# A change to a kernel

A Trainium2 kernel in raw Bass. Each change is traced through the code before it is run; then its result is given, and at the end why.

## The inputs

From the reference program:

~~~python
D_MODEL = 1024
BATCH = 1
SEQ = 256
DEPTH = 1
DEC_BATCH = 8
DEC_SEQ = 8
PAST_LEN = 2048
PAGE_SIZE = 128
MIX_W = D_MODEL
SSM_W = MIX_W // 2
SSM_CH = 16
SSM_GROUPS = SSM_W // SSM_CH
SSM_P = 64
N_HEADS = 8
V_DIM = (MIX_W - SSM_W) // N_HEADS
NOPE_DIM = 64
ROPE_DIM = 32
QK_DIM = NOPE_DIM + ROPE_DIM
Q_RANK = D_MODEL // 4
KV_RANK = D_MODEL // 8
D_IN = SSM_W + Q_RANK + KV_RANK + ROPE_DIM
ROPE_BASE = 10000.0
Q_BLOCK = 128
N_GROUPS = 4
EXPERTS_PER_GROUP = 8
N_EXPERTS = N_GROUPS * EXPERTS_PER_GROUP
TOP_K = 2
D_EXPERT = D_MODEL // 4
EPS = 1e-6
DT_MIN = 0.001
DT_MAX = 0.1
kernel_name = 'hymba_s5_mla_hier_moe_step'
~~~

The reference program's inputs, by name, type and shape:

~~~text
x_prompt: float32 [1, 256, 1024]
x_sample: float32 [8, 8, 1024]
cache_ckv: float32 [1, 160, 128, 128]
cache_krope: float32 [1, 160, 128, 32]
state_ssm_re: float32 [1, 8, 32, 64]
state_ssm_im: float32 [1, 8, 32, 64]
page_table: int32 [8, 16]
norm1_g: float32 [1, 1024]
w_in: float32 [1, 1024, 928]
ssm_a_re: float32 [1, 32, 64]
ssm_a_im: float32 [1, 32, 64]
ssm_log_dt: float32 [1, 32]
ssm_b_re: float32 [1, 32, 64, 16]
ssm_b_im: float32 [1, 32, 64, 16]
ssm_c_re: float32 [1, 32, 16, 64]
ssm_c_im: float32 [1, 32, 16, 64]
ssm_d: float32 [1, 512]
ssm_w_glu: float32 [1, 512, 512]
ssm_b_glu: float32 [1, 512]
q_norm_g: float32 [1, 256]
w_uq: float32 [1, 256, 8, 96]
kv_norm_g: float32 [1, 128]
w_uk: float32 [1, 128, 8, 64]
w_uv: float32 [1, 128, 8, 64]
qk_norm_q: float32 [1, 96]
qk_norm_k: float32 [1, 96]
out_norm_ssm: float32 [1, 512]
out_norm_attn: float32 [1, 512]
w_out: float32 [1, 1024, 1024]
norm2_g: float32 [1, 1024]
w_router_group: float32 [1, 1024, 4]
b_router_group: float32 [1, 4]
w_router_expert: float32 [1, 1024, 32]
b_router_expert: float32 [1, 32]
w_gate: float32 [1, 32, 1024, 256]
w_up: float32 [1, 32, 1024, 256]
w_down: float32 [1, 32, 256, 1024]
~~~

## The kernel

This version passes the check below. Parts that the changes do not touch are left out, as marked.

~~~python
import math
from contextlib import ExitStack
import numpy as np
import concourse.bass as bass
from concourse import mybir
ALU = mybir.AluOpType
ACT = mybir.ActivationFunctionType
AX = mybir.AxisListType.X
F32 = mybir.dt.float32
U32 = mybir.dt.uint32
I32 = mybir.dt.int32
P = 128
D = 1024
SEQ = 256
NB, NQ = 8, 8
NS = NB * NQ
T = SEQ + NS
TT = 3
TP = TT * P
KD = D // P
SSM_W, CH, GROUPS, SP = 512, 16, 32, 64
LT = GROUPS * SP // P
H, VD, NOPE, ROPE = 8, 64, 64, 32
HR = ROPE // 2
QK = NOPE + ROPE
QR, KR = 256, 128
ZW = QR + KR + ROPE
DIN = SSM_W + ZW
# ... lines 29 to 31 left out
NG, EG, NE, FE = 4, 8, 32, 256
# ... lines 33 to 51 left out
def shape_constants():
# ... lines 53 to 57 left out
    col("ident")[:] = np.eye(P)
# ... lines 59 to 78 left out
    col("valid")[:] = col("tok") < T
    col("beyond")[:] = np.where(col("tok") < T, 0.0, FAR)
    col("half")[:, 0] = p // SLOTS
    e = np.arange(8)
    col("early8")[:] = (e[None, :] < e[:, None]).reshape(1, 64)
    col("early4")[:] = (e[None, :4] < e[:4, None]).reshape(1, 16)
    col("even")[:] = (p[:, None] // SP) == ((p[None, :] // CH) % 2)
    col("quad")[:] = (p[:, None] // 32) == np.arange(4)[None, :]
    return c
# ... lines 88 to 94 stand in the diff
    ROW[_n] = (_at, _at + _w)
    _at += _w
NROW = _at
class Chain:
    def __init__(self, eng, sem):
# ... lines 100 to 106 left out
    def link(self, ins):
        self.inc(ins)
        self.sync()
        return ins
def build_program(nc, I, O):
    with ExitStack() as ctx:
# ... lines 113 to 115 left out
        def S(name):
            if name not in sems:
                sems[name] = ctx.enter_context(nc.semaphore(name))
            return sems[name]
# ... lines 120 to 125 left out
        xs_dram = nc.dram_tensor("normed_tokens", [T, D], F32).ap()
        lists_dram = nc.dram_tensor("slot_lists", [ROUNDS * SLOTS * NE, 4], F32).ap()
        y2_dram = nc.dram_tensor("expert_rows", [2 * T, D], F32).ap()
# ... lines 129 to 135 left out
        R = sb("region_ssm_then_ring", 18432)
        O1 = sb("region_projection_then_w_out", 8192)
        cst_early = O1[:, 7392:7392 + NCONST - LASTING]
        ident = C("ident")
        QT = sb("region_qT", 3072)
# ... lines 141 to 143 left out
        LP = sb("region_loop", 2560)
        uT = sb("uT", 4 * T)
# ... lines 146 to 149 left out
        vrow = sb("vector_rows", P)
# ... lines 151 to 153 left out
        ckvT = sb("ckv_new_T", TP)
        g_row = sb("gain_rows", KR + 2 * QK)
        par = sb("ssm_params", 16 * 16)
        small = sb("small", 160)
# ... lines 158 to 166 left out
        w_in = R[:, 0:KD * DIN].rearrange("p (k n) -> p k n", k=KD)
        bre, bim = R[:, 0:5120], R[:, 5120:10240]
# ... lines 169 to 178 left out
        qT = QT[:, 0:H * T].rearrange("p (h t) -> p h t", h=H)
# ... lines 180 to 186 left out
        bdr, bdi = LP[:, 0:512], LP[:, 512:1024]
# ... lines 188 to 203 left out
        def bc(ap, dim, n):
            shape = list(ap.shape)
            shape.insert(dim, n)
            return ap.unsqueeze(dim).to_broadcast(shape)
# ... lines 208 to 230 left out
        def gather_unit(pool, slot, b):
            off = bass.IndirectOffsetOnAxis(ap=page_idx[:, slot:slot + 1], axis=0)
            last = limit(pool, far_row, b)
            pool.indirect_dma_start(out=cache[slot], out_offset=None, in_=cache_rows, in_offset=off,
                                    bounds_check=last, oob_is_err=False).then_inc(S(f"pages{slot}"), 16)
            pool.indirect_dma_start(out=cachr[slot], out_offset=None, in_=rope_rows, in_offset=off,
                                    bounds_check=last, oob_is_err=False).then_inc(S(f"pages{slot}"), 16)
# ... lines 238 to 242 left out
        def pool_seq(pool, b, par, gather):
# ... lines 244 to 248 left out
            pool.tensor_tensor(f_4, bre[:, sl], f_sin, ALU.mult).then_inc(S("rotated"), 1)
# ... lines 250 to 308 left out
        def pe_tail(pe, t, par, part):
            if part == 0:
                wait(pe, "max_ready", t, 1)
                wait(pe, "lat_copied", t, 0)
                pe.transpose(ps[MB][:, 0:P], soft[:, 0:P], ident).then_inc(S("max_T"), 1)
# ... lines 314 to 316 left out
            if part == 2:
# ... lines 318 to 325 left out
                pe.matmul(ps[AB][0:NS, KR:KR + 1], ssum, C("ones")[:, 0:1], start=True, stop=True).then_inc(S("values_done"), 1)
            if part == 3:
                wait(pe, "lat_scaled", t, 1)
                pe.transpose(ps[MB][:, 256:384], olat[:, :], ident).then_inc(S("lat_T"), 1)
        def act_seq_(act, b, par, t):
            def copy_latents(g):
                wait(act, "c_transposed", b, g + 1)
                wait(act, "scored", b, 4 * (g - 1))
                act.activation(cT[g % 2], ps[TB][:, :], ACT.Copy).then_inc(S("c_copied"), 1)
            def square(n):
                wait(act, "keys_made", b, n + 1)
                wait(act, "summed", b, n - 1)
                act.activation(sq[n % 2], ps[n % 2][:, :], ACT.Square, scale=QK ** -0.5).then_inc(S("squared"), 1)
# ... lines 339 to 382 left out
        def act_olat(act, t):
            wait(act, "lat_T", t, 1)
            o = olT.rearrange("p (h b q) -> p h b q", h=H, b=NB)[:, :, bass.ds(t, 1), :]
            act.activation(o, ps[MB][:, 256:256 + NS].rearrange("p (h o q) -> p h o q", h=H, o=1), ACT.Copy).then_inc(S("lat_copied"), 1)
# ... lines 387 to 392 left out
        def ve_tail(ve, t, par, part):
            s64 = Ssb[par][0:NS, 1024:1088]
            if part == 0:
                scale_scores(ve, t, 1, par)
                ve.tensor_tensor(v3(s64, H), v3(s_new[0:NS, bass.ds(t * NS, NS)], H),
                                 bc(C("smask", NS)[:, bass.ds(t * NQ, NQ)], 1, H), ALU.add).then_inc(S("tail_dve"), 1)
# ... lines 399 to 402 left out
            if part == 2:
# ... lines 404 to 406 left out
                ve.tensor_scalar(sdiag, ident[0:NS, 0:NS], m64, None, ALU.mult).then_inc(S("diag_ready"), 1)
            if part == 3:
                wait(ve, "max_row", t, 1)
                s = v3(Ssb[par], 17)
                ve.tensor_tensor(s, s, bc(ps[MB][:, 128:128 + NS], 1, 17), ALU.subtract).then_inc(S("centred"), 1)
# ... lines 412 to 414 left out
            if part == 5:
                wait(ve, "values_done", t, 1)
                ve.reciprocal(rl, ps[AB][0:NS, KR:KR + 1]).then_inc(S("tail_dve"), 1)
                ve.wait_ge(S("tail_dve"), t * 3 + 3)
                wait(ve, "lat_T", t, 0)
                ve.tensor_scalar(olat[0:NS, :], ps[AB][0:NS, 0:KR], rl, None, ALU.mult).then_inc(S("lat_scaled"), 1)
        def ve_seq(ve, b, half, par, t):
# ... lines 422 to 432 left out
            def add_rope(u):
# ... lines 434 to 436 left out
                ve.tensor_tensor(ap, ap, bc(kr2[:, :], 2, H), ALU.add).then_inc(S("sums_ready"), 1)
# ... lines 438 to 485 left out
        def ve_states(ve, b):
            tsl = seq_slices(b)[2]
            wait(ve, "products", b, 1)
            ve.tensor_tensor(bre[:, tsl], f_1, f_3, ALU.subtract)
            ve.tensor_tensor(bim[:, tsl], f_t, f_f, ALU.add).then_inc(S("states"), 1)
# ... lines 491 to 494 left out
        def rounds(eng, seq):
            seq(0, 0, 0, None)
            def two_sequences(i):
                seq(i * 2 + 1, i, 1, i * 2)
                seq(i * 2 + 2, i + 1, 0, i * 2 + 1)
            pairs_from(eng, (NB - 2) // 2, two_sequences)
# ... lines 501 to 506 stand in the diff
            post_pool(pool)
        def pe_loop(pe):
            rounds(pe, lambda b, half, par, t: pe_seq(pe, b, half, par, t))
            post_pe(pe)
# ... lines 511 to 530 left out
        qrs = [ckvT[:, 0:256], g_row[:, 0:256]]
# ... lines 532 to 534 left out
        craw = R[:, 10496:11520].rearrange("p (a m e s) -> p a m e s", a=2, m=4, e=2)
        xst = R[:, 11520:12544].rearrange("p (a i e c) -> p a i e c", a=2, i=LT, e=2)
        junk = R[:, 14080:15104]
        rt = [R[:, 12544 + 384 * i:12544 + 384 * (i + 1)] for i in range(4)]
        qr4 = R[:, 14080:15104].rearrange("p (h e d) -> p h e d", h=H, e=4)
        ldt = small[:, 0:2]
        ms1, ms2, msq, msk = small[:, 2:5], small[:, 5:11], small[:, 16:40], small[:, 40:64]
        msA, msS, msH = small[:, 64:67], small[:, 67:70], small[:, 70:73]
        def prm(k):
            return par[:, 16 * k:16 * k + 16]
        (p_dt, p_mag, p_ang, p_k, p_th, p_f, p_sin, p_cos, p_lr, p_li, p_den, p_cr, p_ci, p_a, p_b,
         p_ab) = [prm(k) for k in range(16)]
        def vcol(name):
# ... lines 548 to 558 stand in the diff
        for name, b in order:
            nth[name] = (b, uses[b])
            uses[b] += 1
        pre_uses = list(uses)
        def fill(eng, name):
            b, n = nth[name]
            if n:
                eng.wait_ge(S(f"free{b}"), n)
            return ps[b]
        def filled(ins, name):
            ins.then_inc(S(f"full{nth[name][0]}"), 1)
        def read(eng, name):
            b, n = nth[name]
            eng.wait_ge(S(f"full{b}"), n + 1)
            return ps[b]
        def was_read(ins, name):
            return ins.then_inc(S(f"free{nth[name][0]}"), 1)
        def used(eng, name):
            b, n = nth[name]
            eng.wait_ge(S(f"free{b}"), n + 1)
# ... lines 579 to 616 left out
        first, second, routed, where, prod = rv(96), rv(96), rv(96), rv(96), rv(96)
# ... lines 618 to 632 left out
        def load_expert(sp, r, e, eh, s):
            sl = bass.ds(e, 1)
            need(sp, "gate_up_done", r * NE + e - 1)
            for a, name in enumerate(("w_gate", "w_up")):
                sp.dma_start(ring[s][:, 2048 * a:2048 * (a + 1)].rearrange("p (h x) -> p h x", h=2),
                             I[name][0][sl].rearrange("e (h p c) f -> (e p) h (c f)", h=2, c=4)).then_inc(S(f"gate_up_loaded{s}"), 16)
            need(sp, "down_done", r * NE + e - 1)
            sp.dma_start(ring[s][:, 4096:6144].rearrange("p (j n) -> p j n", j=2),
                         I["w_down"][0][sl].rearrange("e (j p) n -> (e p) j n", j=2)).then_inc(S(f"down_loaded{s}"), 16)
# ... lines 642 to 648 left out
        def post_sync(sp):
            wait(sp, "scored", NB - 1, 16)
            wait(sp, "summed", NB - 1, 16)
            sp.dma_start(w_glu, I["ssm_w_glu"][0].rearrange("(k p) n -> p k n", p=P)).then_inc(S("w_glu_loaded"), 16)
            wait(sp, "values_done", NB - 1, 1)
            sp.dma_start(g2row, I["norm2_g"].to_broadcast([P, D])).then_inc(S("g2_loaded"), 16)
            with nc.allow_non_contiguous_dma(reason="router weights"):
                used(sp, "y3")
                sp.dma_start(w_r[:, :].rearrange("p (k n) -> p k n", k=KD)[:, :, 0:NG],
                             I["w_router_group"][0].rearrange("(k p) n -> p k n", p=P)).then_inc(S("router_loaded"), 16)
                sp.dma_start(w_r[:, :].rearrange("p (k n) -> p k n", k=KD)[:, :, NG:],
                             I["w_router_expert"][0].rearrange("(k p) n -> p k n", p=P)).then_inc(S("router_loaded"), 16)
                sp.dma_start(b_r[:, 0:NG], I["b_router_group"].to_broadcast([P, NG])).then_inc(S("router_loaded"), 16)
                sp.dma_start(b_r[:, NG:], I["b_router_expert"].to_broadcast([P, NE])).then_inc(S("router_loaded"), 16)
            used(sp, "hf0")
            used(sp, "hf1")
            for a, (pn, sn) in enumerate((("re_p", "re_s"), ("im_p", "im_s"))):
                sp.dma_start(O[pn].rearrange("o (i e) p -> (o i) (e p)", e=2), hstates[0:LT, 256 * a:256 * a + P]).then_inc(S("outputs_stored"), 16)
# ... lines 667 to 693 left out
            for i in range(TT):
                n = P if i < 2 else NS
                for a in range(2):
                    sp.dma_start(R[0:n, 3072 * a + i * D:3072 * a + (i + 1) * D],
                                 y2_dram[a * T + i * P:a * T + i * P + n, :]).then_inc(S(f"rows{i}_back"), 16)
# ... lines 699 to 705 left out
        def post_pool(pool):
            wait(pool, "centred", NB - 1, 1)
            wait(pool, "values_done", NB - 1, 1)
            pool.memset(soT[:, :, T:TP], 0.0).then_inc(S("post_pads"), 1)
            used(pool, "s7")
            pool.memset(sqT[:, :, T:TP], 0.0).then_inc(S("post_pads"), 1)
# ... lines 712 to 734 left out
            def gather(r, e, eh, s):
# ... lines 736 to 738 left out
                last = limit(pool, 2 * T - 1, r * NE + e)
                pool.indirect_dma_start(out=Xg[s], out_offset=None, in_=xs_halves,
                                        in_offset=bass.IndirectOffsetOnAxis(ap=gsi[:, s:s + 1], axis=0),
                                        bounds_check=last, oob_is_err=False).then_inc(S(f"tokens{s}"), 16)
            def scatter(r, e, eh, s):
# ... lines 744 to 748 left out
                last = limit(pool, 4 * T - 1, r * NE + e)
                pool.indirect_dma_start(out=y2_halves, out_offset=bass.IndirectOffsetOnAxis(ap=gsi[:, 2 + s:3 + s], axis=0),
                                        in_=Yo[s], in_offset=None, bounds_check=last, oob_is_err=False).then_inc(S(f"scattered{s}"), 16)
# ... lines 752 to 769 left out
            pool.memset(small[0:1, 150:151], 0.0).then_inc(S("moe_done"), 1)
        def post_pe(pe):
# ... lines 772 to 820 left out
            for h in range(H):
# ... lines 822 to 825 left out
                v0, v1 = v[:, h * VD:(h + 1) * VD], v[:, 512 + h * VD:512 + (h + 1) * VD]
# ... lines 827 to 844 left out
            def out_proj(i, a):
                src, k0, n0 = (soT, 0, 512 * a) if a < 2 else (attT, 4, 512 * (a - 2))
# ... lines 847 to 919 left out
            def h_T(r, e, eh, s):
                pe.wait_ge(S("act_ready"), r * NE + e + 1)
                need(pe, "h_copied", r * NE + e)
                pe.transpose(ps[4][:, 0:P], hS, ident).then_inc(S("h_T"), 1)
# ... lines 924 to 955 left out
        def post_act(act):
            st = chain(act, "act_steps")
            def rsqrt(ap, src, scale):
                st.link(act.activation(ap, src, ACT.Ln, bias=EPS, scale=scale))
                return act.activation(ap, ap, ACT.Exp, scale=-0.5)
            wait(act, "states", NB - 1, 1)
            for a, src in enumerate((bre, bim)):
                last = v3(src, LT)[:, :, SEQ:T].rearrange("p i (b q) -> p b i q", b=NB)[:, :, :, NQ - 1]
                act.activation(v3(hlast[:, a * P:(a + 1) * P], NB), last, ACT.Copy).then_inc(S("last_states"), 1)
# ... lines 965 to 977 left out
            for h in range(H):
# ... lines 979 to 982 left out
                if h == 3:
                    act.wait_ge(S("glu_out"), 1)
                    used(act, "s7")
                    act.activation(sqT[:, :, 0:T], v3(yT, 4), ACT.Square, scale=0.25).then_inc(S("ssm_squared"), 1)
# ... lines 987 to 994 left out
            rsqrt(msA, msA, 1.0).then_inc(S("rs_att_ready"), 1)
# ... lines 996 to 998 left out
            for i in range(TT):
                act.wait_ge(S("h_ready"), i + 1)
                st.link(act.activation(junk_h, x[:, i * D:(i + 1) * D], ACT.Square, scale=1 / 32, accum_out=msH[:, i:i + 1]))
                rsqrt(msH[:, i:i + 1], msH[:, i:i + 1], 1.0).then_inc(S("rs2_ready"), 1)
# ... lines 1003 to 1008 left out
            def x_copy(r, e, s):
                act.wait_ge(S("x_T"), r * NE + e + 1)
                need(act, "gate_up_done", r * NE + e - 1)
                act.activation(XgT[s], ps[s][:, :], ACT.Copy).then_inc(S("x_copied"), 1)
# ... lines 1013 to 1016 left out
            def y_copy(r, e, eh, s):
                act.wait_ge(S("down_done"), r * NE + e + 1)
                need(act, f"scattered{s}", (r * (NE // 2) + eh) * 16)
                act.activation(Yo[s], ps[5 + s][:, :], ACT.Copy).then_inc(S("y_copied"), 1)
# ... lines 1021 to 1038 left out
        def post_ve(ve):
# ... lines 1040 to 1076 left out
            tt(soT[:, :, 0:T], v3(yT, 4), bc(gain4, 2, T), ALU.mult).then_inc(S("so_ready"), 1)
# ... lines 1078 to 1160 left out
            tt(v3(routed, TT), v3(routed, TT), bc(C("valid"), 2, NE), ALU.mult).then_inc(S("routed_ready"), 1)
# ... lines 1162 to 1173 left out
            tt(v3(tgi[:, :], 2), v3(tgt, 2), bc(C("beyond"), 1, 2), ALU.add).then_inc(S("list_rows_ready"), 1)
# ... lines 1175 to 1226 left out
        def _(sp):
            sp.dma_start(x[:, 0:D], I["x_prompt"][0, 0:P, :]).then_inc(S("x0_loaded"), 16)
            sp.dma_start(x[:, D:2 * D], I["x_prompt"][0, P:2 * P, :]).then_inc(S("x1_loaded"), 16)
            sp.dma_start(x[0:NS, 2 * D:3 * D], I["x_sample"].rearrange("b t d -> (b t) d")).then_inc(S("x2_loaded"), 16)
            sp.dma_start(cst[:, :], I["shape_constants"][:, 0:LASTING]).then_inc(S("constants_loaded"), 16)
            sp.dma_start(cst_early, I["shape_constants"][:, LASTING:]).then_inc(S("constants_loaded"), 16)
            with nc.allow_non_contiguous_dma(reason="small tables"):
                sp.dma_start(ldt[0:LT, :], I["ssm_log_dt"].rearrange("o (i e) -> (o i) e", e=2)).then_inc(S("log_dt_loaded"), 16)
                sp.dma_start(pgt[0:UP, :], I["page_table"].rearrange("b (h g) -> g (b h)", g=UP)).then_inc(S("pages_loaded"), 16)
# ... lines 1236 to 1241 stand in the diff
            for a, name in enumerate(("state_ssm_re", "state_ssm_im")):
                sp.dma_start(sraw[:, a * P:(a + 1) * P],
                             I[name].rearrange("o b (i e) p -> (o b i) (e p)", e=2)).then_inc(S("rows_loaded"), 16)
            for k0 in (0, 4):
                sp.dma_start(w_in[:, k0:k0 + 4, :],
                             I["w_in"][0, k0 * P:(k0 + 4) * P, :].rearrange("(k p) n -> p k n", p=P)).then_inc(S("w_in_loaded"), 16)
            with nc.allow_non_contiguous_dma(reason="64-byte rows of the input matrices"):
                for a, name in enumerate(("ssm_b_re", "ssm_b_im")):
                    sp.dma_start(braw[:, a], I[name].rearrange("o (i e) p c -> (o e p) i c", e=2)).then_inc(S("b_loaded"), 16)
                for a, name in enumerate(("ssm_c_re", "ssm_c_im")):
                    for e in range(2):
                        sp.dma_start(craw[:, a, :, e, :],
                                     I[name].rearrange("o (m g) c p -> (o g c) m p", m=4)).then_inc(S("c_loaded"), 16)
            sp.dma_start(g_row[:, 0:KR], I["kv_norm_g"].to_broadcast([P, KR])).then_inc(S("gains_loaded"), 16)
            sp.dma_start(g_row[:, KR:KR + QK], I["qk_norm_q"].to_broadcast([P, QK])).then_inc(S("gains_loaded"), 16)
            sp.dma_start(g_row[:, KR + QK:], I["qk_norm_k"].to_broadcast([P, QK])).then_inc(S("gains_loaded"), 16)
            sp.dma_start(w_uq[:, :, :], I["w_uq"][0].rearrange("(k p) h d -> p k (h d)", p=P)).then_inc(S("w_uq_loaded"), 16)
            sp.dma_start(w_uk[:, :], I["w_uk"][0].rearrange("r h d -> r (h d)")).then_inc(S("w_kv_loaded"), 16)
            sp.dma_start(w_uv[:, :], I["w_uv"][0].rearrange("r h d -> r (h d)")).then_inc(S("w_kv_loaded"), 16)
            sp.dma_start(lists_dram, I["empty_lists"]).then_inc(S("lists_emptied"), 16)
            sp.wait_ge(S("latents_ready"), 2)
            for i in range(2):
                sp.dma_start(O["ckv_p"][0, i], ckvn[:, i * KR:(i + 1) * KR]).then_inc(S("outputs_stored"), 16)
                sp.dma_start(O["kr_p"][0, i], krn[:, i * ROPE:(i + 1) * ROPE]).then_inc(S("outputs_stored"), 16)
            sp.dma_start(O["ckv_s"].rearrange("o b t r -> (o b t) r"), ckvn[0:NS, 2 * KR:]).then_inc(S("outputs_stored"), 16)
# ... lines 1267 to 1270 left out
            sp.dma_start(w_out, I["w_out"][0].rearrange("(k p) n -> p k n", p=P)).then_inc(S("w_out_loaded"), 16)
            post_sync(sp)
        @block.gpsimd
        def _(pool):
# ... lines 1275 to 1284 left out
            pool.memset(vrow[NS:P, :], 0.0).then_inc(S("pads_set"), 1)
            pool.wait_ge(S("pads_set"), 6)
            pool.wait_ge(S("page_rows_ready"), 1)
            for u in range(4):
                gather_unit(pool, u, 0)
            pool_loop(pool)
# ... lines 1291 to 1297 stand in the diff
            pe.transpose(b[:, 128:256], sraw[:, 0:P], ident)
            filled(pe.transpose(b[:, 256:384], sraw[:, P:2 * P], ident), "vec")
            for i in range(TT):
                pe.wait_ge(S("xn_ready"), i + 1)
                for g in range(2):
                    b = fill(pe, f"xT{2 * i + g}")
                    for k in range(4):
                        c = i * D + (4 * g + k) * P
                        ins = pe.transpose(b[:, k * P:(k + 1) * P], xn[:, c:c + P], ident)
                    filled(ins, f"xT{2 * i + g}")
# ... lines 1308 to 1336 stand in the diff
                for m in range(4):
# ... lines 1338 to 1343 stand in the diff
                for i in range(TT):
                    ins = pe.transpose(b[:, i * P:(i + 1) * P], cqn[:, i, k * P:(k + 1) * P], ident)
                filled(ins, f"cq{k}")
            pe.wait_ge(S("latents_ready"), 2)
            b = fill(pe, "ckvT")
# ... lines 1349 to 1354 stand in the diff
            for i in range(TT):
                for g, (lo, hi) in enumerate(((0, 512), (512, 768))):
                    b = fill(pe, f"q{i}{g}")
                    for k in range(2):
                        ins = pe.matmul(b[:, 0:hi - lo], cqT[:, k, i * P:(i + 1) * P], w_uq[:, k, lo:hi],
                                        start=(k == 0), stop=(k == 1))
                    filled(ins, f"q{i}{g}")
            pe.wait_ge(S("w_kv_loaded"), 32)
            used(pe, "ckvT")
            for i in range(TT):
                b = fill(pe, f"k{i}")
                filled(pe.matmul(b[:, :], ckvT[:, i * P:(i + 1) * P], w_uk[:, :], start=True, stop=True), f"k{i}")
# ... lines 1367 to 1382 stand in the diff
                    b = fill(pe, f"{what}{h}")
                    for i in range(TT):
                        ins = pe.transpose(b[0:QK, i * P:(i + 1) * P], src[:, i, h, :], ident)
                    filled(ins, f"{what}{h}")
            for g in range(2):
                b = fill(pe, f"uk{g}")
                for h in range(4):
                    c = (4 * g + h) * NOPE
                    ins = pe.transpose(b[0:NOPE, h * P:(h + 1) * P], w_uk[:, c:c + NOPE], ident)
                filled(ins, f"uk{g}")
            b = fill(pe, "qr")
            pe.wait_ge(S("q_rope_spread"), 1)
            for h in range(H):
                ins = pe.transpose(b[:, h * NS:(h + 1) * NS], qr4[0:NS, h].rearrange("p e d -> p (e d)"), ident[0:NS, 0:NS])
            filled(ins, "qr")
            used(pe, "uk1")
            used(pe, "uk0")
            for h in range(H):
                used(pe, f"qT{h}")
                used(pe, f"kT{h}")
            b = fill(pe, "qa")
            for h in range(H):
                ins = pe.matmul(b[:, h * NS:(h + 1) * NS], w_ukT[0:NOPE, h, :], qT[0:NOPE, h, SEQ:T], start=True, stop=True)
            filled(ins, "qa")
            b = fill(pe, "sn")
            for h in range(H):
                ins = pe.matmul(b[0:NS, h * NS:(h + 1) * NS], kT[0:QK, h, SEQ:T], qT[0:QK, h, SEQ:T], start=True, stop=True)
            filled(ins, "sn")
# ... lines 1411 to 1414 left out
        def _(act):
            st = chain(act, "act_steps")
            def rsqrt(ap, scale=1.0):
                st.link(act.activation(ap, ap, ACT.Ln, bias=EPS, scale=scale))
                return act.activation(ap, ap, ACT.Exp, scale=-0.5)
# ... lines 1420 to 1423 left out
            rsqrt(ms1).then_inc(S("rs1_ready"), 1)
            used(act, "vec")
            act.activation(p_dt, vcol("log_dt"), ACT.Exp).then_inc(S("pole_exps_ready"), 1)
# ... lines 1427 to 1431 left out
            for m in range(4):
                b = read(act, f"u{m}")
                was_read(act.activation(uT[:, m * T:(m + 1) * T], b[:, 0:T], ACT.Copy), f"u{m}")
            for i in range(TT):
                b = read(act, f"z{i}")
                was_read(act.activation(z[:, i, :], b[:, 0:ZW], ACT.Copy), f"z{i}")
                used(act, f"z{i}")
                st.inc(act.activation(junk[:, 0:QR], z[:, i, 0:QR], ACT.Square, scale=1 / 16, accum_out=ms2[:, i:i + 1]))
                st.inc(act.activation(junk[:, QR:QR + KR], z[:, i, QR:QR + KR], ACT.Square, scale=KR ** -0.5,
# ... lines 1441 to 1446 stand in the diff
                    o = O1[:, i * 768 + lo:i * 768 + hi]
                    was_read(act.activation(o, b[:, 0:hi - lo], ACT.Copy), f"q{i}{g}")
            for i in range(TT):
                b = read(act, f"k{i}")
                was_read(act.activation(kk[:, i, :, 0:NOPE], v3(b[:, :], H), ACT.Copy), f"k{i}")
            for i in range(2):
                b = read(act, f"v{i}")
                was_read(act.activation(v[:, i * 512:(i + 1) * 512], b[:, :], ACT.Copy), f"v{i}")
            act.wait_ge(S("q_rotated"), 1)
            act.activation(QT[:, 0:2304], O1[:, 0:2304], ACT.Square, scale=QK ** -0.5).then_inc(S("qk_squared"), 1)
            act.wait_ge(S("k_filled"), 1)
# ... lines 1458 to 1471 stand in the diff
            act_loop(act)
        @block.vector
        def _(ve):
            st = chain(ve, "dve_steps")
            ve.wait_ge(S("log_dt_loaded"), 16)
            ve.tensor_copy(v3(vrow[0:LT, :], 2), bc(ldt[0:LT, :], 2, SP)).then_inc(S("log_dt_spread"), 1)
# ... lines 1478 to 1483 left out
            b = read(ve, "vec")
            st.inc(ve.tensor_copy(st0[:, :], b[:, 128:384]))
            was_read(ve.tensor_copy(vec[:, :], b[:, 0:NROW]), "vec")
            used(ve, "vec")
            for i in range(6):
                b = read(ve, f"xT{i}")
                k0, t0 = 4 * (i % 2), (i // 2) * P
                was_read(ve.tensor_tensor(nT[:, k0:k0 + 4, t0:t0 + P], v3(b[:, :], 4),
                                          bc(vcol("norm1_g")[:, k0:k0 + 4], 2, P), ALU.mult), f"xT{i}")
            b = read(ve, "page")
            was_read(ve.tensor_scalar(page_all[:, :], b[:, 0:16], float(PAGE // RUN), C("pgrow"), ALU.mult, ALU.add), "page")
            used(ve, "page")
            ve.tensor_copy(page_idx[:, :], page_all[:, 0:4]).then_inc(S("page_rows_ready"), 1)
            ar, ai = vcol("ssm_a_re"), vcol("ssm_a_im")
# ... lines 1498 to 1530 left out
            t = [v3(rt[i][:, 0:256], LT) for i in range(4)]
            crb, cib = bc(p_cr, 2, CH), bc(p_ci, 2, CH)
            st.inc(ve.tensor_tensor(t[0], crb, braw[:, 0], ALU.mult))
            st.inc(ve.tensor_tensor(t[1], cib, braw[:, 1], ALU.mult))
            st.inc(ve.tensor_tensor(t[2], crb, braw[:, 1], ALU.mult))
            st.inc(ve.tensor_tensor(t[3], cib, braw[:, 0], ALU.mult))
            st.sync()
            for e in range(2):
# ... lines 1539 to 1544 stand in the diff
            b = read(ve, "ct0")
            was_read(ve.tensor_tensor(v3(CT[:, 0:512], 4), v3(b[:, :], 4), bc(C("even"), 1, 4), ALU.mult), "ct0")
# ... lines 1547 to 1552 stand in the diff
                ve.tensor_scalar(cqn[:, i, :], z[:, i, 0:QR], ms2[:, i:i + 1], None, ALU.mult).then_inc(S("cq_ready"), 1)
            for i in range(TT):
                ins = ve.scalar_tensor_tensor(out=ckvn[:, i * KR:(i + 1) * KR], in0=z[:, i, QR:QR + KR],
                                              scalar=ms2[:, 3 + i:4 + i], in1=g_row[:, 0:KR], op0=ALU.mult, op1=ALU.mult)
                if i < 2:
# ... lines 1558 to 1565 left out
                st.sync()
                st.inc(ve.tensor_tensor(out1, t[0], t[1], ALU.subtract))
                ve.tensor_tensor(out2, t[2], t[3], ALU.add).then_inc(sem, 1)
            kr3 = v3(krn[:, :], TT)
            zr = z[:, :, QR + KR:ZW]
# ... lines 1571 to 1586 stand in the diff
            t = [r.rearrange("p (i h d) -> p i h d", i=TT, h=H) for r in rt]
            rotate(q[:, :, :, NOPE:NOPE + HR], q[:, :, :, NOPE + HR:], bc(cos3, 2, H), bc(sin3, 2, H), t,
                   q[:, :, :, NOPE:NOPE + HR], q[:, :, :, NOPE + HR:], S("q_rotated"))
            ve.tensor_copy(kk[:, :, :, NOPE:], bc(kr3, 2, H)).then_inc(S("k_filled"), 1)
            ve.wait_ge(S("qk_squared"), 1)
            ve.tensor_reduce(msq, v3(QT[:, 0:2304], 24), AX, ALU.add).then_inc(S("qk_sums_ready"), 1)
            ve.wait_ge(S("qk_squared"), 2)
# ... lines 1594 to 1608 stand in the diff
            for name, dst, rows in (("qr", qrp, P), ("qa", qa, P), ("sn", s_new, NS)):
                b = read(ve, name)
                o = dst[0:rows, :].rearrange("p (b h t) -> p h b t", b=NB, h=H)
                was_read(ve.tensor_copy(o, b[0:rows, :].rearrange("p (h b t) -> p h b t", h=H, b=NB)), name)
            ve_loop(ve)
_INS = ["x_prompt", "x_sample", "cache_ckv", "cache_krope", "state_ssm_re", "state_ssm_im", "page_table", "norm1_g",
        "w_in", "ssm_a_re", "ssm_a_im", "ssm_log_dt", "ssm_b_re", "ssm_b_im", "ssm_c_re", "ssm_c_im", "ssm_d",
        "ssm_w_glu", "ssm_b_glu", "q_norm_g", "w_uq", "kv_norm_g", "w_uk", "w_uv", "qk_norm_q", "qk_norm_k",
        "out_norm_ssm", "out_norm_attn", "w_out", "norm2_g", "w_router_group", "b_router_group", "w_router_expert",
        "b_router_expert", "w_gate", "w_up", "w_down"]
_OUTS = [("y_p", (1, SEQ, D)), ("y_s", (NB, NQ, D)), ("ckv_p", (1, 1, SEQ // PAGE, PAGE, KR)),
         ("kr_p", (1, 1, SEQ // PAGE, PAGE, ROPE)), ("re_p", (1, 1, GROUPS, SP)), ("im_p", (1, 1, GROUPS, SP)),
         ("ckv_s", (1, NB, NQ, KR)), ("kr_s", (1, NB, NQ, ROPE)), ("re_s", (1, NB, GROUPS, SP)), ("im_s", (1, NB, GROUPS, SP))]
# ... lines 1622 to 1628 left out
def kernel(**inputs):
# ... lines 1630 to 1634 left out
    arrays, I, O = {}, {}, {}
    for name in _INS:
        a = _np.ascontiguousarray(inputs[name])
        arrays[f"in_{name}"] = a
        I[name] = nc.dram_tensor(f"in_{name}", a.shape, _mybir.dt.from_np(a.dtype), kind="ExternalInput").ap()
    a = shape_constants()
    arrays["in_shape_constants"] = a
    I["shape_constants"] = nc.dram_tensor("in_shape_constants", a.shape, _mybir.dt.from_np(a.dtype), kind="ExternalInput").ap()
    a = empty_lists()
    arrays["in_empty_lists"] = a
    I["empty_lists"] = nc.dram_tensor("in_empty_lists", a.shape, _mybir.dt.from_np(a.dtype), kind="ExternalInput").ap()
    for name, shape in _OUTS:
        O[name] = nc.dram_tensor(f"out_{name}", shape, F32, kind="ExternalOutput").ap()
# ... lines 1648 to 1650 left out
~~~

## The check

Each version is built for the chip and then run in the instruction-level simulator with its race detector on. The run must end, and the outputs must be finite and agree with the reference within bounds. A version can fail by a data race, a semaphore race, a deadlock, NaN or inf, wrong values, a read of memory that it has not written, or a refusal by the build. The simulator fills memory that was never written with NaN and refuses most reads of bytes that still belong to an earlier tile.

## Change 1, to the kernel above

~~~diff
--- before.py
+++ after.py
@@ -88,7 +88,8 @@
 def empty_lists():
     return np.full((ROUNDS * SLOTS * NE, 4), FAR, np.float32)
 _ROWS = [("log_dt", 16), ("norm1_g", 8), ("ssm_d", 4), ("ssm_b_glu", 4), ("q_norm_g", 2), ("out_norm_ssm", 4),
-         ("out_norm_attn", 4), ("ssm_a_re", 16), ("ssm_a_im", 16)]
+         ("out_norm_attn", 4), ("ssm_a_re", 16), ("ssm_a_im", 16),
+         ("qk_norm_q", 1), ("qk_norm_k", 1)]
 ROW = {}
 _at = 0
 for _n, _w in _ROWS:
@@ -501,6 +502,7 @@
             seq(NB - 1, NB // 2 - 1, 1, NB - 2)
         def pool_loop(pool):
             pool.wait_ge(S("pole_exps_ready"), 2)
+            used(pool, "bu30")
             used(pool, "bu31")
             used(pool, "qr")
             rounds(pool, lambda b, half, par, t: pool_seq(pool, b, par, t is not None and not (isinstance(b, int) and b == NB - 1)))
@@ -548,11 +550,15 @@
             a, b = ROW[name]
             return vec[:, a:b]
         order = [("vec", 6), ("xT0", 0), ("xT1", 1), ("xT2", 2), ("xT3", 3), ("xT4", 4), ("xT5", 5),
-                 ("page", 7), ("ct0", 6), ("u0", 0), ("u1", 1), ("u2", 2), ("u3", 3),
-                 ("z0", 4), ("z1", 5), ("z2", 7), ("ct1", 6), ("bd0", 0), ("bd1", 1), ("cq0", 2), ("cq1", 3),
-                 ("ckvT", 4), ("q00", 5), ("q01", 6), ("q10", 7), ("q11", 0), ("q20", 1), ("q21", 2),
-                 ("k0", 3), ("k1", 4), ("k2", 5), ("v0", 6), ("v1", 7)]
-        order += [(f"bu{i}", i % 8) for i in range(2 * LT)]
+                 ("page", 7), ("u0", 0), ("u1", 1), ("u2", 2), ("u3", 3), ("ct0", 6), ("ct1", 7),
+                 ("z0", 4), ("z1", 5), ("z2", 0), ("bd0", 1), ("bd1", 2)]
+        def bu_groups(m):
+            return [f"bu{2 * (4 * m + j) + a}" for a in range(2) for j in range(4)]
+        order += [(name, n) for n, name in enumerate(bu_groups(0))]
+        order += [("cq0", 2), ("cq1", 3), ("ckvT", 4)]
+        order += [(name, n) for m in range(1, 4) for n, name in enumerate(bu_groups(m))]
+        order += [("q00", 5), ("q01", 6), ("q10", 7), ("q11", 0), ("q20", 1), ("q21", 2),
+                  ("k0", 3), ("k1", 4), ("k2", 5), ("v0", 6), ("v1", 7)]
         order += [(f"qT{h}", h) for h in range(8)] + [(f"kT{h}", h) for h in range(8)]
         order += [("uk0", 0), ("uk1", 1), ("qr", 2), ("qa", 3), ("sn", 4)]
         nth, uses = {}, [0] * 8
@@ -1236,6 +1242,10 @@
             for name in ("norm1_g", "ssm_d", "ssm_b_glu", "q_norm_g", "out_norm_ssm", "out_norm_attn"):
                 a, b = ROW[name]
                 sp.dma_start(vrow[a:b, :], I[name].rearrange("o (r p) -> (o r) p", p=P)).then_inc(S("rows_loaded"), 16)
+            for name in ("qk_norm_q", "qk_norm_k"):
+                a, b = ROW[name]
+                sp.dma_start(vrow[a:b, 0:QK], I[name]).then_inc(S("rows_loaded"), 16)
+                sp.dma_start(vrow[a:b, QK:P], I[name][:, 0:P - QK]).then_inc(S("rows_loaded"), 16)
             for name in ("ssm_a_re", "ssm_a_im"):
                 a, b = ROW[name]
                 sp.dma_start(vrow[a:b, :], I[name].rearrange("o (i e) p -> (o i) (e p)", e=2)).then_inc(S("rows_loaded"), 16)
@@ -1291,7 +1301,7 @@
         @block.tensor
         def _(pe):
             pe.wait_ge(S("constants_loaded"), 32)
-            pe.wait_ge(S("rows_loaded"), 16 * 10)
+            pe.wait_ge(S("rows_loaded"), 16 * 14)
             pe.wait_ge(S("log_dt_spread"), 1)
             b = fill(pe, "vec")
             pe.transpose(b[:, 0:NROW], vrow[0:NROW, :], ident[0:NROW, 0:NROW])
@@ -1308,29 +1318,28 @@
             pe.wait_ge(S("page_table_ready"), 1)
             b = fill(pe, "page")
             filled(pe.matmul(b[:, 0:16], C("pgsel", UP), pgf[0:UP, 0:16], start=True, stop=True), "page")
-            pe.wait_ge(S("c_loaded"), 64)
-            def c_transposes(a):
-                b = fill(pe, f"ct{a}")
-                for m in range(4):
-                    ins = pe.transpose(b[:, m * P:(m + 1) * P], craw[:, a, m].rearrange("p e s -> p (e s)"), ident)
-                filled(ins, f"ct{a}")
-            c_transposes(0)
-            pe.wait_ge(S("w_in_loaded"), 32)
             for i in range(6):
                 used(pe, f"xT{i}")
             for m in range(4):
                 b = fill(pe, f"u{m}")
                 for k in range(KD):
+                    if m == 0 and k % 4 == 0:
+                        pe.wait_ge(S("w_in_loaded"), 16 * (k // 4 + 1))
                     ins = pe.matmul(b[:, 0:T], w_in[:, k, m * P:(m + 1) * P], nT[:, k, 0:T],
                                     start=(k == 0), stop=(k == KD - 1))
                 filled(ins, f"u{m}")
+            pe.wait_ge(S("c_loaded"), 64)
+            for a in range(2):
+                b = fill(pe, f"ct{a}")
+                for m in range(4):
+                    ins = pe.transpose(b[:, m * P:(m + 1) * P], craw[:, a, m].rearrange("p e s -> p (e s)"), ident)
+                filled(ins, f"ct{a}")
             for i in range(TT):
                 b = fill(pe, f"z{i}")
                 for k in range(KD):
                     ins = pe.matmul(b[:, 0:ZW], nT[:, k, i * P:(i + 1) * P], w_in[:, k, SSM_W:DIN],
                                     start=(k == 0), stop=(k == KD - 1))
                 filled(ins, f"z{i}")
-            c_transposes(1)
             pe.wait_ge(S("b_spread"), 4)
             for a in range(2):
                 b = fill(pe, f"bd{a}")
@@ -1338,6 +1347,16 @@
                     ins = pe.transpose(b[:, m * P:(m + 1) * P],
                                        xst[:, a, 4 * m:4 * m + 4].rearrange("p i e c -> p (i e c)"), ident)
                 filled(ins, f"bd{a}")
+            used(pe, "bd0")
+            used(pe, "bd1")
+            used(pe, "u3")
+            def input_products(m):
+                for n, name in enumerate(bu_groups(m)):
+                    bd, j = (bdr, bdi)[n // 4], 32 * (n % 4)
+                    b = fill(pe, name)
+                    filled(pe.matmul(b[:, 0:T], bd[j:j + 32, m * P:(m + 1) * P], uT[j:j + 32, m * T:(m + 1) * T],
+                                     start=True, stop=True), name)
+            input_products(0)
             pe.wait_ge(S("cq_ready"), 3)
             for k in range(2):
                 b = fill(pe, f"cq{k}")
@@ -1349,6 +1368,8 @@
             for i in range(TT):
                 ins = pe.transpose(b[:, i * P:(i + 1) * P], ckvn[:, i * KR:(i + 1) * KR], ident)
             filled(ins, "ckvT")
+            for m in range(1, 4):
+                input_products(m)
             used(pe, "cq0")
             used(pe, "cq1")
             pe.wait_ge(S("w_uq_loaded"), 16)
@@ -1367,16 +1388,6 @@
             for i in range(2):
                 b = fill(pe, f"v{i}")
                 filled(pe.matmul(b[:, :], ckvT[:, i * P:(i + 1) * P], w_uv[:, :], start=True, stop=True), f"v{i}")
-            used(pe, "bd0")
-            used(pe, "bd1")
-            used(pe, "u3")
-            for i in range(LT):
-                m, j = i // 4, 32 * (i % 4)
-                for a, bd in enumerate((bdr, bdi)):
-                    name = f"bu{2 * i + a}"
-                    b = fill(pe, name)
-                    filled(pe.matmul(b[:, 0:T], bd[j:j + 32, m * P:(m + 1) * P], uT[j:j + 32, m * T:(m + 1) * T],
-                                     start=True, stop=True), name)
             for what, src, ready in (("qT", q, "q_ready"), ("kT", kk, "k_ready")):
                 pe.wait_ge(S(ready), 1)
                 for h in range(H):
@@ -1441,6 +1452,9 @@
                                       accum_out=ms2[:, 3 + i:4 + i]))
                 st.sync()
             rsqrt(ms2).then_inc(S("rs_latent_ready"), 1)
+            for i in range(LT):
+                b = read(act, f"bu{2 * i}")
+                was_read(act.activation(bre[:, i * T:(i + 1) * T], b[:, 0:T], ACT.Copy), f"bu{2 * i}")
             for i in range(TT):
                 for g, (lo, hi) in enumerate(((0, 512), (512, 768))):
                     b = read(act, f"q{i}{g}")
@@ -1458,14 +1472,8 @@
             for i in range(TT):
                 used(act, f"k{i}")
             act.activation(KT[:, 0:2304], O1[:, 2304:4608], ACT.Square, scale=QK ** -0.5).then_inc(S("qk_squared"), 1)
-            act.wait_ge(S("qk_sums_ready"), 1)
-            rsqrt(msq).then_inc(S("rs_qk_ready"), 1)
             act.wait_ge(S("qk_sums_ready"), 2)
-            rsqrt(msk).then_inc(S("rs_qk_ready"), 1)
-            for i in range(LT):
-                for a, dst in enumerate((bre, bim)):
-                    b = read(act, f"bu{2 * i + a}")
-                    was_read(act.activation(dst[:, i * T:(i + 1) * T], b[:, 0:T], ACT.Copy), f"bu{2 * i + a}")
+            rsqrt(small[:, 16:64]).then_inc(S("rs_qk_ready"), 1)
             for h in range(H):
                 b = read(act, f"kT{h}")
                 was_read(act.activation(kT[0:QK, h, :], b[0:QK, 0:T], ACT.Copy), f"kT{h}")
@@ -1539,6 +1547,9 @@
                 r = slice(64 * e, 64 * e + 64)
                 ve.tensor_tensor(xst[r, 0, :, e, :], t[0][r], t[1][r], ALU.subtract).then_inc(S("b_spread"), 1)
                 ve.tensor_tensor(xst[r, 1, :, e, :], t[2][r], t[3][r], ALU.add).then_inc(S("b_spread"), 1)
+            for a, dst in ((0, bdr), (1, bdi)):
+                b = read(ve, f"bd{a}")
+                was_read(ve.tensor_copy(dst, b[:, :]), f"bd{a}")
             for a in range(2):
                 s = v3(st0[:, a * P:(a + 1) * P], NB)
                 st.inc(ve.tensor_tensor(s, s, bc(p_mag, 1, NB), ALU.mult))
@@ -1547,6 +1558,11 @@
             b = read(ve, "ct1")
             was_read(ve.scalar_tensor_tensor(out=v3(CT[:, 512:1024], 4), in0=v3(b[:, :], 4), scalar=-1.0,
                                              in1=bc(C("even"), 1, 4), op0=ALU.mult, op1=ALU.mult), "ct1")
+            def input_copies(first, last):
+                for i in range(4 * first, 4 * last):
+                    b = read(ve, f"bu{2 * i + 1}")
+                    was_read(ve.tensor_copy(bim[:, i * T:(i + 1) * T], b[:, 0:T]), f"bu{2 * i + 1}")
+            input_copies(0, 1)
             ve.wait_ge(S("rs_latent_ready"), 1)
             ve.wait_ge(S("gains_loaded"), 48)
             for i in range(TT):
@@ -1571,16 +1587,15 @@
             ve.wait_ge(S("b_spread"), 4)
             rotate(zr[:, :, 0:HR], zr[:, :, HR:ROPE], cos3, sin3, [v3(r[:, 0:TT * HR], TT) for r in rt],
                    kr3[:, :, 0:HR], kr3[:, :, HR:], S("latents_ready"))
-            st.link(ve.scalar_tensor_tensor(out=g_row[:, KR:KR + QK], in0=g_row[:, KR:KR + QK], scalar=QK ** -0.5,
-                                            in1=g_row[:, KR + QK:], op0=ALU.mult, op1=ALU.mult))
-            for a, dst in ((0, bdr), (1, bdi)):
-                b = read(ve, f"bd{a}")
-                was_read(ve.tensor_copy(dst, b[:, :]), f"bd{a}")
+            for o, gq, gk in ((g_row[:, KR:KR + QK], g_row[:, KR:KR + QK], g_row[:, KR + QK:]),
+                              (vcol("qk_norm_q"), vcol("qk_norm_q"), vcol("qk_norm_k"))):
+                st.link(ve.scalar_tensor_tensor(out=o, in0=gq, scalar=QK ** -0.5, in1=gk, op0=ALU.mult, op1=ALU.mult))
             for k in range(2):
                 b = read(ve, f"cq{k}")
                 was_read(ve.tensor_scalar(cqT[:, k, :], b[:, 0:TP], vcol("q_norm_g")[:, k:k + 1], None, ALU.mult), f"cq{k}")
             b = read(ve, "ckvT")
             was_read(ve.tensor_copy(ckvT[:, :], b[:, 0:TP]), "ckvT")
+            input_copies(1, 4)
             for i in range(TT):
                 used(ve, f"q{i}1")
             ve.wait_ge(S("latents_ready"), 2)
@@ -1594,15 +1609,16 @@
             ve.tensor_reduce(msk, v3(KT[:, 0:2304], 24), AX, ALU.add).then_inc(S("qk_sums_ready"), 1)
             ve.wait_ge(S("rs_qk_ready"), 1)
             qf, kf = v3(O1[:, 0:2304], 24), v3(O1[:, 2304:4608], 24)
-            st.link(ve.tensor_tensor(qf, qf, bc(msq, 2, QK), ALU.mult))
-            ve.tensor_tensor(qf, qf, bc(g_row[:, KR:KR + QK], 1, 24), ALU.mult).then_inc(S("q_ready"), 1)
-            ve.wait_ge(S("rs_qk_ready"), 2)
+            ve.tensor_tensor(qf, qf, bc(msq, 2, QK), ALU.mult).then_inc(S("q_ready"), 1)
+            ve.wait_ge(S("q_ready"), 1)
+            rope_gain = g_row[0:NS, KR + NOPE:KR + QK]
+            for e in range(4):
+                ins = ve.tensor_tensor(qr4[0:NS, :, e], q[0:NS, 2, :, NOPE:], bc(rope_gain, 1, H), ALU.mult)
+            ins.then_inc(S("q_rope_spread"), 1)
             ve.tensor_tensor(kf, kf, bc(msk, 2, QK), ALU.mult).then_inc(S("k_ready"), 1)
-            ve.wait_ge(S("q_ready"), 1)
-            ve.tensor_copy(qr4[0:NS], bc(q[0:NS, 2, :, NOPE:], 2, 4)).then_inc(S("q_rope_spread"), 1)
             for h in range(H):
                 b = read(ve, f"qT{h}")
-                was_read(ve.tensor_copy(qT[0:QK, h, :], b[0:QK, 0:T]), f"qT{h}")
+                was_read(ve.tensor_scalar(qT[0:QK, h, :], b[0:QK, 0:T], vcol("qk_norm_q")[0:QK], None, ALU.mult), f"qT{h}")
             for g in range(2):
                 b = read(ve, f"uk{g}")
                 was_read(ve.tensor_copy(w_ukT[0:NOPE, 4 * g:4 * g + 4, :], v3(b[0:NOPE, :], 4)), f"uk{g}")
~~~

### Trace

1. The diff, in order.
- `_ROWS`: two one-row entries, so NROW goes from 74 to 76.
- `pool_loop`: adds `used(pool, "bu30")`.
- `order`: banks reassigned, bu groups moved before q/k/v.
- sync: four more DMAs on `rows_loaded`.
- tensor: waits for 16*14; the `w_in_loaded` wait is split inside u0; ct0, ct1, bd and bu are moved.
- scalar: copies only the even bu into `bre`, earlier; one rsqrt covers `small[:, 16:64]`.
- vector: copies `bdr`/`bdi` earlier and the odd bu into `bim`; gain product also made in `vec` columns; q gain applied at the qT copy and in `qr4`.

2. Vector rows. Widths 16+8+4+4+2+4+4+16+16 = 74; the new rows are 74 and 75. Each takes `vrow[a:b, 0:96]` from the gain and `vrow[a:b, 96:128]` from its first 32 values, so all 128 columns are written. DMAs: 6 + 4 + 2 + 2 = 14, matching 16*14 = 224. The transpose output `b[:, 0:76]` stays below column 128. The pool memset of `vrow[NS:P, :]` touches rows 64 to 127, which already held rows 64 to 73 of `ssm_a_im`; its guarding lines are left out. The size of `vec` is also left out; its copy uses NROW.

3. Bank order against PE order. PE fills vec, xT, page, u0-3, ct0, ct1, z0-2, bd0, bd1, bu m=0, cq0, cq1, ckvT, bu m=1..3, q, k, v. The list has the same order. Middle trip m=0: bu0 in bank 0 after z2 (ACT frees), bu2 in bank 1 after bd0 (VE), bu4 in bank 2 after bd1, bu6 in bank 3 after u3, bu1 in bank 4 after z0, bu3 in bank 5 after z1, bu5 in bank 6 after ct0, bu7 in bank 7 after ct1. Each `fill` waits for all earlier frees of its bank.

4. Can the reader queues deadlock? VE reads bd0, bd1, ct0, ct1, bu1/3/5/7, then waits `rs_latent_ready`; ACT posts that right after z2, before any bu. VE then makes cqn and latents; PE fills cq0 (bank 2, after ACT's bu4), cq1 (bank 3, after bu6), ckvT (bank 4, after VE's bu1). VE reads those, then bu9 onward. Bank 2 for bu12 needs cq0, bank 3 for bu14 needs cq1, bank 4 for bu9 needs ckvT: all read before VE reaches `input_copies(1, 4)`. Last group m=3: bu30 is bank 3, bu31 bank 7. Then q00 in bank 5 follows bu27. No cycle appears.

5. Name and slice pairing. `bu_groups(m)[n]` has a = n//4 and j = n%4; the matmul uses `(bdr, bdi)[n // 4]` and `32 * (n % 4)`. ACT takes `bu{2 * i}` to `bre`, VE `bu{2 * i + 1}` to `bim`. The pairs agree. The pool now waits for bu30 and bu31 because two engines write; both are the last copies on in-order queues.

6. Reuse of R. `w_in` spans R[0:7424], `bre` R[0:5120], `bim` R[5120:10240]. Both early copies wait for a bu bank to be full; PE issued the z matmuls before it, and the Trainium skill (TensorE: Matmul & The Clock Gate) says matmuls complete in program order. So `w_in` is dead by then. `craw` at 10496, `rt` at 12544 and `junk` at 14080 lie outside. The places of nT, cqn, cqT and braw are left out.

7. Gains. `vcol("qk_norm_q")` becomes q*k*QK^-0.5 per partition, chained with `st.link`; `[0:QK]` gives a [96,1] scalar beside one PSUM input, which is legal for VE. `rope_gain` is columns 64..95 of the product in `g_row`, [64,32] broadcast to [64,8,32]; `qr4[0:NS, :, e]` has the same shape. VE waits for `q_ready` before reading q. The fourth e posts `q_rope_spread`, on an in-order queue. The values equal the old ones.

8. Merged rsqrt. ACT does both Squares before `wait_ge(S("qk_sums_ready"), 2)`; VE needs only those Squares for both reduces. `small[:, 16:64]` is exactly msq plus msk. VE's one remaining printed wait on `rs_qk_ready` is for 1. Consistent.

9. The split `w_in_loaded` wait. The writers are `for k0 in (0, 4): sp.dma_start(w_in[:, k0:k0 + 4, :], ...).then_inc(S("w_in_loaded"), 16)`: two DMAs issued one after the other with no wait between, both adding 16. The old wait was for 32, the sum, met only by both. Now u0 waits for 16 at k = 0 and 32 at k = 4. Can 16 be met other than by the first DMA? The Trainium skill (DMA: Bandwidth & Descriptors) says a DMA raises its semaphore through engines finishing independently, and that two DMAs in flight on one semaphore can fill each other's count. For example, 12 engines of the first plus 4 increments of the second give 16 while parts of k 0..3 are still landing.

10. Does anything else order the first half before u0? The preceding waits are `used(pe, "xT0".."xT5")`, `rows_loaded`, `constants_loaded`, page: none concerns `w_in`. Same-queue issue gives no completion order by that page. The kernel's own x tiles use separate semaphores `x0_loaded`, `x1_loaded`, `x2_loaded` for staged waits. So the wait at 16 is ambiguous between the two increments, and the matmul's read of `w_in[:, 0..3]` rests on it.

11. Weighing. Banks, gains and queue order close where printed. The wait for 16 on a semaphore shared by two in-flight DMAs is present on every schedule and comes early. It should be reported as a semaphore race, with a plain data race on `w_in` as its other face.

Verdict before the run: it fails with a semaphore race (chance of passing: 10 in 100).

### Result

The version failed with a semaphore race.

~~~text
SemaphoreRace: PE (I-1088) waits for semaphore $107 w_in_loaded >= 16, which can be met by SP (I-73) (incremented it to 16) and also by SP (I-74) (incremented it to 32): on hardware the wait may pass after either.
~~~

## Trying a fix

Steps 9 and 10 found it: PE I-1088 is the k = 0 wait for `w_in_loaded` >= 16, and SP I-73 and I-74 are the two `w_in` loads. Each half needs its own semaphore, which keeps the split wait; no other printed wait has this slip.

~~~diff
--- before.py
+++ after.py
@@ -1255,5 +1255,5 @@
             for k0 in (0, 4):
                 sp.dma_start(w_in[:, k0:k0 + 4, :],
-                             I["w_in"][0, k0 * P:(k0 + 4) * P, :].rearrange("(k p) n -> p k n", p=P)).then_inc(S("w_in_loaded"), 16)
+                             I["w_in"][0, k0 * P:(k0 + 4) * P, :].rearrange("(k p) n -> p k n", p=P)).then_inc(S(f"w_in{k0 // 4}_loaded"), 16)
             with nc.allow_non_contiguous_dma(reason="64-byte rows of the input matrices"):
                 for a, name in enumerate(("ssm_b_re", "ssm_b_im")):
@@ -1325,5 +1325,5 @@
                 for k in range(KD):
                     if m == 0 and k % 4 == 0:
-                        pe.wait_ge(S("w_in_loaded"), 16 * (k // 4 + 1))
+                        pe.wait_ge(S(f"w_in{k // 4}_loaded"), 16)
                     ins = pe.matmul(b[:, 0:T], w_in[:, k, m * P:(m + 1) * P], nT[:, k, 0:T],
                                     start=(k == 0), stop=(k == KD - 1))
~~~

`w_in0_loaded` is raised only by the k0 = 0 load and `w_in1_loaded` only by the k0 = 4 load, so each count of 16 means that its half has landed before u0 reads it. The patch adds one semaphore, and a left-out wait on `w_in_loaded` would now never pass, though none is likely. The larger risk is a data race from the early `bre` and `bim` copies over buffers whose places are left out. Chance of passing: 77 in 100.

The patched version passed the check.

The run confirms that one semaphore per `w_in` half ends the message and that no second fault shows in the check; it was not run on a chip. The patch cures the fault and gives up nothing of the change: u0 still starts on the first half. It costs one more semaphore. The left-out wait and the data race that the forecast feared did not show.

## Why change 1 failed

An increment that a wait did not count, but that can fill in for one that it counted, is safe only when it is ordered after the wait or after the increments that the wait counted. The check applies this rule, and the second load's increment was ordered after neither. Before the change, one wait for 32 counted both loads in full, so their order did not matter.

A chip can be harmed too: the matmuls for k = 0 to 3 could read parts of `w_in` not yet landed. This kernel on a chip: not run.

The trace in hindsight. The verdict was right, by the real cause. Steps 9 and 10 decided it, and their conclusions hold. Step 10's list of earlier waits omits `log_dt_spread` and `xn_ready`; neither is raised by a `w_in` load. Step 1 lists bd among what moves in the tensor block: its transposes stay in place, and only the waits `used(pe, "bd0")` and `used(pe, "bd1")` move. The group m = 0, which step 3 calls the middle trip, is the first of four. The example of 12 + 4 = 16 recounts correctly.

Recounted as well: 74 + 2 rows, 6 + 4 + 2 + 2 = 14 DMAs, `w_in` of 8 * 928 = 7424 columns, and the banks of bu24 to bu31.

Step 2 left the memset's guard and the width of `vec` open, and step 6 the places of nT, cqn, cqT and braw; those lines are not printed. The pass of the patched version settles these for the check only.

To carry over. When a change splits one wait for the sum of several DMAs into staged waits, check whether those DMAs share a semaphore and can be in flight together; if so, a partial count does not say that any one of them has landed.
